# A change to a kernel

A Trainium2 kernel in raw Bass. Each change is traced through the code before it is run; then its result is given, and at the end why.

## The inputs

From the reference program:

~~~python
D_MODEL = 1024
BATCH = 1
SEQ = 256
DEPTH = 1
DEC_BATCH = 1
DEC_SEQ = 64
PAST_LEN = 128
CHUNK = 64
SSM_HEADS = 16
SSM_HEAD_DIM = 64
D_SSM = SSM_HEADS * SSM_HEAD_DIM
SSM_GROUPS = 2
D_STATE = 128
CONV_W = 4
D_CONV = D_SSM + 2 * SSM_GROUPS * D_STATE
SSD_CHUNK = CHUNK
ATT_HEADS = 8
ATT_HEAD_DIM = 64
D_ATT = ATT_HEADS * ATT_HEAD_DIM
LEFT_CHUNKS = 8
ATT_LEFT = LEFT_CHUNKS * CHUNK
BAND = ATT_LEFT + CHUNK
REL_CLIP = 128
ATT_SCALE = ATT_HEAD_DIM ** -0.5
D_MIX = D_SSM + D_ATT
D_IN_PROJ = D_SSM + D_CONV + SSM_HEADS + 3 * D_ATT
N_EXPERTS = 32
TOP_K = 4
D_FF = D_MODEL
SWIGLU_ALPHA = 1.702
SWIGLU_LIMIT = 7.0
MOE_BLOCK = 128
EPS = 1e-5
kernel_name = "hybrid_ssd_chunkattn_moe_stream_step"
_drawn_inputs = setup_inputs
def setup_inputs(seed: int = 0) -> dict:
    key = jax.random.key(seed)
    ks = jax.random.split(key, 25)
    f32 = jnp.float32
    nrm = lambda k, shape, s: jax.random.normal(k, shape, f32) * s
    att_rows = min(ATT_LEFT, PAST_LEN)
    dt0 = jnp.exp(jax.random.uniform(ks[10], (DEPTH, SSM_HEADS), f32, math.log(1e-3), math.log(1e-1)))
    return {
        'x_prompt': nrm(ks[0], (BATCH, SEQ, D_MODEL), 1.0),
        'x_sample': nrm(ks[1], (DEC_BATCH, DEC_SEQ, D_MODEL), 1.0),
        'cache_k': nrm(ks[2], (DEPTH, DEC_BATCH, att_rows, ATT_HEADS, ATT_HEAD_DIM), 1.0),
        'cache_v': nrm(ks[3], (DEPTH, DEC_BATCH, att_rows, ATT_HEADS, ATT_HEAD_DIM), 1.0),
        'state_conv': nrm(ks[4], (DEPTH, DEC_BATCH, CONV_W - 1, D_CONV), 1.0),
        'state_ssm': nrm(ks[5], (DEPTH, DEC_BATCH, SSM_HEADS, SSM_HEAD_DIM, D_STATE), 0.1),
        'norm_mix_g': 1.0 + nrm(ks[6], (DEPTH, D_MODEL), 0.02),
        'w_in': nrm(ks[7], (DEPTH, D_MODEL, D_IN_PROJ), D_MODEL ** -0.5),
        'conv_w': nrm(ks[8], (DEPTH, CONV_W, D_CONV), CONV_W ** -0.5),
        'conv_b': nrm(ks[9], (DEPTH, D_CONV), 0.02),
        'dt_bias': dt0 + jnp.log(-jnp.expm1(-dt0)),
        'a_log': jnp.log(jax.random.uniform(ks[11], (DEPTH, SSM_HEADS), f32, 1.0, 16.0)),
        'd_skip': 1.0 + nrm(ks[12], (DEPTH, SSM_HEADS), 0.1),
        'ssm_norm_g': 1.0 + nrm(ks[13], (DEPTH, D_SSM), 0.02),
        'att_norm_g': 1.0 + nrm(ks[14], (DEPTH, D_ATT), 0.02),
        'rel_bias_table': nrm(ks[15], (DEPTH, ATT_HEADS, 2 * REL_CLIP + 1), 0.1),
        'w_out': nrm(ks[16], (DEPTH, D_MIX, D_MODEL), D_MIX ** -0.5),
        'norm_ffn_g': 1.0 + nrm(ks[17], (DEPTH, D_MODEL), 0.02),
        'w_router': nrm(ks[18], (DEPTH, D_MODEL, N_EXPERTS), D_MODEL ** -0.5),
        'b_router': nrm(ks[19], (DEPTH, N_EXPERTS), 0.01),
        'w_gate_up': nrm(ks[20], (DEPTH, N_EXPERTS, D_MODEL, 2 * D_FF), D_MODEL ** -0.5),
        'b_gate_up': nrm(ks[21], (DEPTH, N_EXPERTS, 2 * D_FF), 0.02),
        'w_down': nrm(ks[22], (DEPTH, N_EXPERTS, D_FF, D_MODEL), D_FF ** -0.5),
        'b_down': nrm(ks[23], (DEPTH, N_EXPERTS, D_MODEL), 0.02),
        'norm_final_g': 1.0 + nrm(ks[24], (D_MODEL,), 0.02),
    }
def setup_inputs(seed=0):
    import zlib
    import numpy as np
    out = dict(_drawn_inputs(seed))
    spreads = {}
    factors = {'b_gate_up': 6.84, 'b_down': 7.736, 'norm_final_g': 2.837}
    for name, (base, spread) in spreads.items():
        noise = np.random.default_rng([zlib.crc32(name.encode()), seed]).standard_normal(out[name].shape)
        drawn = base * np.exp(spread * noise) if base else spread * noise
        out[name] = jnp.asarray(drawn.astype(out[name].dtype))
    for name, factor in factors.items():
        out[name] = (out[name] * factor).astype(out[name].dtype)
    return out
~~~

## The kernel

This version passes the check below. Parts that the changes do not touch are left out, as marked.

~~~python
import numpy as np
import concourse.bass as bass
from concourse import mybir
from contextlib import ExitStack
D = 1024
SP, SS = 256, 64
HEADS, P_HEAD, NSTATE, GROUPS = 16, 64, 128, 2
D_SSM = HEADS * P_HEAD
D_CONV = D_SSM + 2 * GROUPS * NSTATE
TAPS = 4
AH, AD = 8, 64
D_ATT = AH * AD
# ... lines 13 to 16 left out
NE, TOPK, F = 32, 4, 1024
# ... lines 18 to 20 left out
ROWS = [128, 128, 64]
NT = 3
# ... lines 23 to 26 left out
KD = D // 128
# ... lines 28 to 43 left out
KEYS = ([128], [128, 128], [PAST, SS])
# ... lines 45 to 48 left out
def build(nc, x_prompt, x_sample, cache_k, cache_v, state_conv, state_ssm,
# ... lines 50 to 58 left out
    X = mybir.AxisListType.X
    ctx = ExitStack()
    with ctx:
        def sb(name, shape, dt=f32):
            return ctx.enter_context(nc.sbuf_tensor(name, shape, dt))
# ... lines 64 to 71 left out
        r6 = sb("r6", [128, 4096])
        lg = sb("lg", [128, NT, NE])
        expo = sb("expo", [128, NT, NE])
        chosen = sb("chosen", [128, NT, NE])
        pg = sb("pg", [128, NE, 2 * NT])
        pcur = sb("pcur", [128, NT])
        gprev = sb("gprev", [128, NT])
        nbk = sb("nbk", [128, 4, NE])
        bej = sb("bej", [128, 2])
        before = sb("before", [1, NE], i32)
        blocks = sb("blocks", [1, 1], i32)
        expert_of = sb("expert_of", [1, 128], i32)
        place_of = sb("place_of", [1, 128], i32)
        with ExitStack() as early:
            def sb_early(name, shape):
                return early.enter_context(nc.sbuf_tensor(name, shape, f32))
# ... lines 88 to 98 stand in the diff
            n = int(np.prod(dims))
            v = region[:, at:at + n]
            if len(dims) == 2:
                return v.rearrange("p (a b) -> p a b", b=dims[1])
            if len(dims) == 3:
                return v.rearrange("p (a b c) -> p a b c", b=dims[1], c=dims[2])
            return v
        x = view(r1, 0, NT, D)
        z = view(r1, 0, NT, D)
        hT = view(r2, 0, KD, HC)
        kt = view(r2, 0, NT, D_ATT)
        late_slot = ring[:, SLOTS - 1, :]
        s_raw = late_slot[:, 0:1024].rearrange("p (c n) -> p c n", n=NSTATE)
        cso = late_slot[:, 1024:1024 + D_CONV]
        mixS = late_slot[:, 0:8 * TC].rearrange("p (k n) -> p k n", n=TC)
        mixA = late_slot[:, 8 * TC:12 * TC].rearrange("p (k n) -> p k n", n=TC)
        s_out = (late_slot[:, 2560:3584].rearrange("p (c n) -> p c n", n=NSTATE), view(r2, 1536, 8, NSTATE))
        pad = view(r3, 0, CT, HC + 3)
        xs = view(r3, 0, NT, D)
        bt = view(r3, 3072, NT, 256)
        xn = view(r3, 0, NT, D)
        ot = xn[:, :, 0:D_ATT]
# ... lines 121 to 123 left out
        eq = r4[:, 0:NT * TOPK * NE].rearrange("p (t k e) -> p t k e", k=TOPK, e=NE)
# ... lines 125 to 140 left out
        scratch = view(r6, 3072, D)
        dau = view(r6, 0, 8, 128)
        ee2 = (view(r6, 1024, 8, 128), view(e3, 0, 8, 128))
        xdt2 = (view(r6, 2048, 8, P_HEAD), view(e3, 1024, 8, P_HEAD))
        xw2 = (view(r6, 2560, 8, P_HEAD), view(e3, 1536, 8, P_HEAD))
        yo = view(r6, 3072, 8, P_HEAD)
        gm = view(r6, 3584, GROUPS, 128)
        hfT = (view(r6, 0, KD, 128), view(r6, 1024, KD, 128), view(r6, 2048, KD, SS))
        squares = view(r2, 0, D)
        xe = view(r6, 0, HALF)
        xt = view(r6, 512, 4, 2, CAP)
        ug = view(r6, 1024, HALF)
        sg = view(r6, 1536, HALF)
        uu = view(r6, 2048, HALF)
        ac = view(r6, 2560, HALF)
        at = view(r6, 3072, 4, 2, CAP)
# ... lines 157 to 162 stand in the diff
        xrest = view(r2, 1536, D)
        gfin = view(r2, 512, D)
        lgp = (view(r2, 1024, 128), view(r2, 1152, 128), view(r2, 1280, SS))
        chosen01 = view(r2, 1408, NE)
        ident = sb("ident", [128, 128])
        identb = sb("identb", [128, 128], bf16)
        stack = sb("stack", [128, NE])
        row_of = sb("row_of", [128, NE])
        upper = sb("upper", [128, 128])
        lower = sb("lower", [128, 128])
        ones = sb("ones", [128, 128])
        iota = sb("iota", [128, TC + 1])
        rank = iota[:, 1:TC + 1]
        prevT = sb("prevT", [128, CT, 3])
        cst = sb("cst", [128, CT, 6])
# ... lines 178 to 199 left out
        ps4 = sb("ps4", [128, NT])
        pidx = sb("pidx", [128, 1])
        PS = ctx.enter_context(nc.psum_tensor("PS", [128, 8, 512], f32))
        table_d = nc.dram_tensor("bias_table_clipped", (AH, 383), f32)
        names = """consts gain_in head_in late_in eps_ready par_mm par_ready cvhist_in ext_out bias_in sraw_in gfin_in ssq xnorm
            hT_mm hT_ready hist_mm hist_ev ck_mm ck_ready sraw_mm sraw_ev proj_mm proj_ev conv_done silu_done dt_mm t2_mm t2_dve
            dtc_ready ln_done cst_ready cst_mm cso_ready cso_out ktv_out lane_mm lane_ev dau_ready seg_mm seg_exp gt_mm
            gm_ready ed_ready m_ready xw_ready y_mm y_ev yb_free hst_mm hst_ev sout_out sqrt2 rec2 mixn turn_mm mixS_ready
            qk_mm mx_ready exp_ready pT_mm pT_ready pv_mm o_ready sqrt5 att_mm mixA_ready out_mm out_ev
            sqrt3 rstd_ready xn_ready hf_mm hf_dve hf_act lgp_mm pl_ready lgt_mm chosen_ready chosen01_ready rexp pv_ready pos_mm route_ready p_ready xe_mm ct_mm xe_ev
            xt_mm xt_ev gu_mm gate_mm gs_used gs_used1 gs_used2 ds_used g_ready sig_ready glu_ready up_ready act_ready
            comb_mm o_ev c_ready at_mm at_ev d_mm yy_ready bej_ready bej_mm b_hi brow_ready yyl_ready sel_ready rows_in up_in
            gates_ready gates_mm hi_ready mid_ready rest_ready xb_ready pcur_ready gates_held sqrt4 fin_ready y_out
# ... lines 213 to 218 left out
        def bank(b, rows=128):
# ... lines 220 to 229 left out
        def _(sp):
# ... lines 231 to 245 left out
            sp.dma_start(x[0:SS, 2, :], x_sample[0, :, :]).then_inc(x_in[2], 16)
# ... lines 247 to 281 left out
            for t in range(2):
                sp.wait_ge(s["fin_ready"], t + 1)
                sp.dma_start(y_prompt[0, 128 * t:128 * t + 128, :], xn[:, t, :]).then_inc(s["y_out"], 16)
            sp.wait_ge(s["fin_ready"], 3)
            sp.dma_start(y_sample[0, :, :], xn[0:SS, 2, :]).then_inc(s["y_out"], 16)
            sp.wait_ge(s["y_out"], 48)
            sp.wait_ge(s["ktv_out"], 6 * 16)
# ... lines 289 to 291 left out
        def _(pool):
            g = nc.gpsimd
            npc = [0]
            def step(ins):
                npc[0] += 1
                ins.then_inc(s["pchain"], 1)
                pool.wait_ge(s["pchain"], npc[0])
            for m in (upper, lower, ident, ones):
                step(g.memset(m[:, :], 0.0 if m is ident else 1.0))
            step(g.affine_select(out=ident[:, :], in_=ident[:, :], compare_op=ALU.not_equal, fill=1.0,
                                 base=0, pattern=[[-1, 128]], channel_multiplier=1))
            step(g.affine_select(out=upper[:, :], in_=upper[:, :], compare_op=ALU.is_ge, fill=0.0,
                                 base=0, pattern=[[1, 128]], channel_multiplier=-1))
            step(g.affine_select(out=lower[:, :], in_=lower[:, :], compare_op=ALU.is_gt, fill=0.0,
                                 base=0, pattern=[[-1, 128]], channel_multiplier=1))
            step(g.iota(iota_i, pattern=[[1, TC + 1]], base=0, channel_multiplier=0))
            step(g.tensor_copy(iota[:, :], iota_i))
            step(g.iota(pidx_i, pattern=[[0, 1]], base=0, channel_multiplier=1))
            step(g.tensor_copy(pidx[:, :], pidx_i))
            step(g.tensor_copy(identb[:, :], ident[:, :]))
            step(g.tensor_tensor(row_of[:, :], ident[:, 0:NE], ident[:, 2 * NE:3 * NE], ALU.add))
            step(g.tensor_tensor(row_of[:, :], row_of[:, :], ident[:, 3 * NE:4 * NE], ALU.add))
            step(g.tensor_tensor(stack[:, :], row_of[:, :], ident[:, NE:2 * NE], ALU.add))
            step(g.memset(pad[:, :, 0:3], 0.0))
            step(g.memset(hT[:, :, 256:259], 0.0))
            g.memset(stat[:, :], 1.0).then_inc(s["consts"], 1)
            def late(dst, src):
                pool.dma_start(dst, src).then_inc(s["late_in"], 16)
            late(ck[:, :], cache_k[0, 0].rearrange("n h d -> n (h d)"))
            late(cv[:, :], cache_v[0, 0].rearrange("n h d -> n (h d)"))
            late(wr[:, :, :], w_router[0].rearrange("(k p) n -> p k n", p=128))
            late(brt[:, :], b_router[0:1, :].to_broadcast([128, NE]))
            pool.dma_start(s_raw, state_ssm[0, 0].rearrange("(c a) p n -> (a p) c n", a=2)).then_inc(s["sraw_in"], 16)
# ... lines 325 to 331 stand in the diff
                else:
                    pool.wait_ge(s["hst_ev"], 2)
                pool.dma_start(dst[0, 0].rearrange("(c a) p n -> (a p) c n", a=2), s_out[n]).then_inc(s["sout_out"], 16)
            def residual(t):
                pool.wait_ge(s["sqrt2"], t + 1)
                if t < 2:
                    pool.wait_ge(s["lane_mm"], LANE_MIX[t])
                else:
                    pool.wait_ge(s["turn_mm"], 1)
                src = x_prompt[0, 128 * t:128 * t + 128, :] if t < 2 else x_sample[0, :, :]
                pool.dma_start(x[0:ROWS[t], t, :], src).then_inc(xres_in[t], 16)
            def bias_rows(m, arrived):
                for part in PART_ROWS:
                    pool.dma_start(b_gu[part:part + NE, m, :], b_gate_up[0][:, D * m:D * m + D]).then_inc(arrived, 16)
            residual(0)
            state_out(0, ssm_prompt)
# ... lines 348 to 350 left out
            for t in range(NT):
# ... lines 352 to 354 left out
                pool.dma_start(kd.rearrange("n h d -> n (h d)"), kt[0:rows, t, :]).then_inc(s["ktv_out"], 16)
                pool.dma_start(vd.rearrange("n h d -> n (h d)"), vt[0:rows, t, :]).then_inc(s["ktv_out"], 16)
            state_out(1, ssm_sample)
            pool.wait_ge(s["y_ev"], 6)
            bias_rows(1, s["up_in"])
            for c in range(4):
                pool.dma_start(b_dn[32 * c:32 * c + 32], b_down[0][:, 512 * (c // 2):512 * (c // 2) + 512])\
                    .then_inc(s["up_in"], 16)
            residual(2)
            pool.wait_ge(s["sout_out"], 2 * 16)
            for m in range(2):
                raw, parts = b_gu[:, m, :], b_gu3[:, D * m:D * m + D]
                pool.wait_ge(s["b_hi"], 2 * m + 1)
                step(g.memset(parts[NE:2 * NE], 0.0))
                for low in PART_ROWS[1:]:
                    step(g.tensor_tensor(raw[low:128], raw[low:128], parts[low:128], ALU.subtract))
                    last = g.tensor_copy(parts[low:128], raw[low:128])
                    if low < PART_ROWS[-1]:
# ... lines 373 to 386 stand in the diff
        @block.scalar
        def _(act):
            a = nc.scalar
            ac_n = [0]
            def step(ins):
                ac_n[0] += 1
                ins.then_inc(s["achain"], 1)
                act.wait_ge(s["achain"], ac_n[0])
            def gain(dst, src):
                act.dma_start(dst, src).then_inc(s["gain_in"], 16)
            def head(dst, src):
                act.dma_start(dst, src).then_inc(s["head_in"], 16)
            for at0, src in ((0, norm_mix_g[0]), (8, norm_ffn_g[0]), (16, ssm_norm_g[0]), (24, att_norm_g[0]), (28, conv_b[0])):
                k = src.shape[0] // 128
                gain(praw[at0:at0 + k, :], src.rearrange("(k p) -> k p", p=128))
            gain(praw[40:88, :], conv_w[0].rearrange("j (k p) -> (j k) p", p=128))
# ... lines 403 to 406 left out
            for t in range(NT):
# ... lines 408 to 410 left out
                a.activation(stat[0:rows, 3 + t:4 + t], stat[0:rows, t:t + 1], ACT.Sqrt,
                             scale=1.0 / D, bias=stat[0:rows, 10:11]).then_inc(s["ssq"], 1)
# ... lines 413 to 420 left out
            def copy_rows(dst, t, cols, b, func=ACT.Copy):
                if t < 2:
                    return a.activation(dst[:, t, cols], PS[:, b, :], func)
                for q in range(2):
                    last = a.activation(dst[0:SS, t, cols.start + 256 * q:cols.start + 256 * q + 256],
                                        PS[64 * q:64 * q + 64, b, 0:256], func)
                return last
            for c in range(CT):
                act.wait_ge(s["proj_mm"], c + 1)
                a.activation(pad[:, c, 3:3 + HC], PS[:, c % 4, 0:HC], ACT.Copy).then_inc(s["proj_ev"], 1)
# ... lines 431 to 438 left out
            for h in range(2):
                for t in range(NT):
                    n = CT + NT * h + t
                    act.wait_ge(s["proj_mm"], n + 1)
                    copy_rows(z, t, slice(512 * h, 512 * h + 512), n % 4, ACT.Silu).then_inc(s["proj_ev"], 1)
# ... lines 444 to 448 left out
            def feature_out(c):
                a.activation(qk[:, c, :], PS[:, lane(), 0:HC], ACT.Copy).then_inc(s["lane_ev"], 1)
            def values_out(t):
                copy_rows(vt, t, slice(0, 512), lane()).then_inc(s["lane_ev"], 1)
            def keys_out(t):
                a.activation(kt[0:ROWS[t], t, :], PS[0:ROWS[t], lane(), :], ACT.Copy).then_inc(s["lane_ev"], 1)
# ... lines 455 to 462 left out
            def state_rows(n, q, b):
                return a.activation(s_out[n][:, 4 * q:4 * q + 4, :], bank(b).rearrange("p (k n) -> p k n", k=4), ACT.Copy)
# ... lines 465 to 474 left out
                a.activation(ee2[i % 2][0:rows, :, 0:rows], seg_ps(PS, rows), ACT.Exp).then_inc(s["seg_exp"], 1)
# ... lines 476 to 495 left out
            def exponents(i):
                t, rows = i // 2, ROWS[i // 2]
                nk = (128, 256, PAST + SS)[t]
# ... lines 499 to 540 left out
            for q in range(2):
                a.activation(z[0:SS, 2, 512 * q:512 * q + 512], z[0:SS, 2, 512 * q:512 * q + 512], ACT.Identity,
                             scale=stat[0:SS, 18 + q:19 + q]).then_inc(s["mixn"], 1)
# ... lines 544 to 550 left out
            a.activation(b_gu3[:, 0:D], b_gu[:, 0, :], ACT.Copy).then_inc(s["b_hi"], 1)
            exponents(2)
            act.wait_ge(s["up_in"], 7 * 16)
            a.activation(yy2[:, 0, :], b_dn, ACT.Copy).then_inc(s["b_hi"], 1)
            a.activation(b_gu3[:, D:2 * D], b_gu[:, 1, :], ACT.Copy).then_inc(s["b_hi"], 1)
            norm_att(0)
            exponents(3)
            act.wait_ge(s["sout_out"], 16)
            attended_out(0)
            exponents(4)
            norm_att(1)
            attended_out(1)
            exponents(5)
            act.wait_ge(s["ktv_out"], 6 * 16)
            def mean_square(t):
                rows = ROWS[t]
                act.wait_ge(s["out_ev"], (12, 14, OUT_PARTS)[t])
                step(a.activation(squares[0:rows], x[0:rows, t, :], ACT.Square, accum_out=stat[0:rows, t:t + 1]))
                a.activation(stat[0:rows, 3 + t:4 + t], stat[0:rows, t:t + 1], ACT.Sqrt,
# ... lines 570 to 579 stand in the diff
                a.activation(xn[0:rows, t, :], x[0:rows, t, :], ACT.Identity, scale=stat[0:rows, 6 + t:7 + t])\
                    .then_inc(s["xn_ready"], 1)
            def half_turned(t):
                rows = ROWS[t]
                act.wait_ge(s["hf_mm"], 2 * t + 2)
                a.activation(hfT[t][:, 4:8, :], PS[:, hf_banks(t)[1], :].rearrange("p (k n) -> p k n", k=4)[:, :, 0:rows],
                             ACT.Copy).then_inc(s["hf_act"], 1)
            mean_square(0)
            half_turned(0)
            norm_att(2)
            high_parts(0)
            middle_parts(0)
            mean_square(1)
            half_turned(1)
            normalised_rows(1)
            mean_square(2)
# ... lines 596 to 605 left out
            a.activation(xe, bank(3), ACT.Copy).then_inc(s["xe_ev"], 1)
            act.wait_ge(s["gates_mm"], 1)
            a.activation(place[:, 0:TC], PS[:, 4, 0:TC], ACT.Copy).then_inc(s["c_ready"], 1)
            act.wait_ge(s["route_ready"], 1)
            total = act.value_load(blocks[0:1, 0:1], min_val=NE, max_val=MAX_BLOCKS)
            with act.Fori(0, total) as b:
# ... lines 612 to 615 left out
                a.activation(place[:, :], PS[:, 5, 0:128 * NT], ACT.Copy).then_inc(s["c_ready"], 1)
                act.wait_ge(s["xe_mm"], b + 2)
                a.activation(xe, bank(3), ACT.Copy).then_inc(s["xe_ev"], 1)
                act.wait_ge(s["at_mm"], b + 1)
                a.activation(at.rearrange("p a b c -> p (a b c)"), bank(4), ACT.Copy).then_inc(s["at_ev"], 1)
                act.wait_ge(s["d_mm"], b + 1)
                a.activation(yy2[:, 0, :], bank(2), ACT.Copy).then_inc(s["yy_ready"], 1)
            for t in range(NT):
                act.wait_ge(s["o_ev"], 6 * total + 2 * t + 4)
                step(a.activation(r6[0:ROWS[t], 0:D], x[0:ROWS[t], t, :], ACT.Square,
                                  accum_out=stat[0:ROWS[t], t:t + 1]))
                a.activation(stat[0:ROWS[t], 3 + t:4 + t], stat[0:ROWS[t], t:t + 1], ACT.Sqrt,
                             scale=1.0 / D, bias=stat[0:ROWS[t], 10:11]).then_inc(s["sqrt4"], 1)
        @block.vector
        def _(dve):
            v = nc.vector
            vc = [0]
            def step(ins):
                vc[0] += 1
                ins.then_inc(s["vchain"], 1)
                dve.wait_ge(s["vchain"], vc[0])
# ... lines 637 to 663 left out
            for c in range(CT):
                dve.wait_ge(s["proj_ev"], c + 1)
                step(v.tensor_copy(pad[:, c, 259:262], prevT[:, c, :]))
                step(v.tensor_scalar(conv[:, c, :], pad[:, c, 0:HC], cw[:, c, 0:1], cb[:, c:c + 1], ALU.mult, ALU.add))
                for j in range(1, TAPS):
                    ins = v.scalar_tensor_tensor(conv[:, c, :], pad[:, c, j:j + HC], cw[:, c, j:j + 1],
                                                 conv[:, c, :], ALU.mult, ALU.add)
# ... lines 671 to 683 left out
            for t in range(NT):
                step(v.tensor_tensor(dA[0:ROWS[t], t, :], PS[0:ROWS[t], 4, 16 * t:16 * t + 16],
                                     dtb[0:ROWS[t], :], ALU.add))
# ... lines 687 to 695 left out
            step(v.tensor_tensor(dt[:, :, :], dA[:, :, :], dtt[:, :, :], ALU.add))
# ... lines 697 to 709 left out
            def segments(i):
                t, gg, rows = i // 2, i % 2, ROWS[i // 2]
                v.tensor_tensor(dau[0:rows, :, 0:rows], bc(dA[0:rows, t, 8 * gg:8 * gg + 8].unsqueeze(2), rows, 8, rows),
                                bc(upper[0:rows, 0:rows].unsqueeze(1), rows, 8, rows), ALU.mult)\
                    .then_inc(s["dau_ready"], 1)
            def operands(i):
                t, gg, rows = i // 2, i % 2, ROWS[i // 2]
                hs = slice(8 * gg, 8 * gg + 8)
                xdt, xw, ee = xdt2[i % 2], xw2[i % 2], ee2[i % 2]
                if gg == 0:
                    dve.wait_ge(s["ed_ready"], t + 1)
                    ins = v.tensor_tensor(gm[0:rows, :, 0:rows],
                                          PS[0:rows, 0, 64:320].rearrange("p (g n) -> p g n", g=2)[:, :, 0:rows],
                                          bc(upper[0:rows, 0:rows].unsqueeze(1), rows, 2, rows), ALU.mult)
# ... lines 724 to 749 left out
            def add_part(t, h, b, scale):
                if t < 2:
                    xx = x[:, t, 512 * h:512 * h + 512]
                    last = v.scalar_tensor_tensor(xx, bank(b), scale, xx, ALU.mult, ALU.add)
                else:
                    for q in range(2):
                        xx = x[0:SS, 2, 512 * h + 256 * q:512 * h + 256 * q + 256]
                        part = PS[64 * q:64 * q + SS, b, 0:256]
                        if scale is None:
                            last = v.tensor_tensor(xx, xx, part, ALU.add)
                        else:
                            last = v.scalar_tensor_tensor(xx, part, scale[64 * q:64 * q + SS], xx, ALU.mult, ALU.add)
# ... lines 762 to 767 left out
            for i in range(6):
                t, gg, rows = i // 2, i % 2, ROWS[i // 2]
                hs = slice(8 * gg, 8 * gg + 8)
# ... lines 771 to 781 left out
                zh = z[0:rows, t, 512 * gg:512 * gg + 512].rearrange("p (h d) -> p h d", d=P_HEAD)
                hh = (hst, hst_s)[t // 2][:, 512 * gg:512 * gg + 512].rearrange("p (h d) -> p h d", d=P_HEAD)
                step(v.tensor_tensor(acc[0:rows], acc[0:rows], heads(4, rows), ALU.add))
                if t:
                    step(v.tensor_tensor(yo[0:rows], heads(5, rows),
                                         bc(edec[0:rows, t, 8 * gg:8 * gg + 8].unsqueeze(2), rows, 8, P_HEAD), ALU.mult))
                    step(v.tensor_tensor(hh, hh, bc(edec[:, t, 32 + 8 * gg:40 + 8 * gg].unsqueeze(2), 128, 8, P_HEAD), ALU.mult))
                    v.tensor_tensor(hh, hh, heads(6, 128), ALU.add).then_inc(s["yb_free"], 1)
                    step(v.tensor_tensor(acc[0:rows], acc[0:rows], yo[0:rows], ALU.add))
                else:
                    v.tensor_copy(hh, heads(6, 128)).then_inc(s["yb_free"], 1)
                if i == 0:
                    dve.wait_ge(s["proj_ev"], CT + 2 * NT)
                v.tensor_tensor(zh, acc[0:rows], zh, ALU.mult).then_inc(s["y_ev"], 1)
                if i in (3, 5):
                    u = (i - 3) // 2
# ... lines 798 to 804 stand in the diff
                dve.wait_ge(s["qk_mm"], i + 1)
                if i:
                    dve.wait_ge(s["pT_mm"], i)
                step(v.scalar_tensor_tensor(
                    sc[0:rows, :, 0:nk],
                    PS[0:rows, 2 * (i % 2):2 * (i % 2) + 2, :].rearrange("p b (h n) -> p (b h) n", h=2)[:, :, 0:nk],
                    float(AD) ** -0.5, backwards(bias[0:rows, 4 * hg:4 * hg + 4, :], 255 - b0, nk), ALU.mult, ALU.add))
                if i:
                    sums_turned(i - 1)
                v.tensor_reduce(mx[0:rows, :], sc[0:rows, :, 0:nk], axis=X, op=ALU.max, negate=True)\
                    .then_inc(s["mx_ready"], 1)
            def sums_turned(i):
                if i:
                    dve.wait_ge(s["o_ready"], i)
                step(v.reciprocal(rs[:, :], sm[:, :]))
            def attended(i):
                t, hg, rows = i // 2, i % 2, ROWS[i // 2]
                dve.wait_ge(s["pv_mm"], i + 1)
# ... lines 823 to 835 left out
            v.reciprocal(stat[0:SS, 18:20], stat[0:SS, 18:20]).then_inc(s["rec2"], 1)
# ... lines 837 to 861 left out
            attended(4)
            dve.wait_ge(s["b_hi"], 2)
            step(v.tensor_tensor(yy2[:, 1, :], b_dn, yy2[:, 0, :].bitcast(f32), ALU.subtract))
            dve.wait_ge(s["sqrt5"], 2)
            step(v.reciprocal(stat[:, 17:18], stat[:, 17:18]))
            weights_turned(5)
            sums_turned(5)
            add_att(2)
            def rstd(t):
                rows = ROWS[t]
                dve.wait_ge(s["sqrt3"], t + 1)
                return v.reciprocal(stat[0:rows, 6 + t:7 + t], stat[0:rows, 3 + t:4 + t])
            def normalised_rows(t):
                rows = ROWS[t]
                v.tensor_scalar(xn[0:rows, t, :], x[0:rows, t, :], stat[0:rows, 6 + t:7 + t], None, ALU.mult)\
                    .then_inc(s["xn_ready"], 1)
# ... lines 878 to 887 stand in the diff
                    dve.wait_ge(s["hf_mm"], 2 * t + h + 1)
                    last = v.tensor_copy(hfT[t][:, 4 * h:4 * h + 4, :],
                                         PS[:, hf_banks(t)[h], :].rearrange("p (k n) -> p k n", k=4)[:, :, 0:rows])
                last.then_inc(s["hf_dve"], 1)
            def partial_logits(t):
                dve.wait_ge(s["lgp_mm"], t + 1)
                v.tensor_copy(lgp[t], PS[:, lgt_bank(t), 0:ROWS[t]]).then_inc(s["pl_ready"], 1)
            def logits_max(t):
                rows = ROWS[t]
                dve.wait_ge(s["lgt_mm"], t + 1)
                step(v.scalar_tensor_tensor(lg[0:rows, t, :], PS[0:rows, lgt_bank(t), 256:256 + NE], stat[0:rows, 6 + t:7 + t],
                                            brt[0:rows, :], ALU.mult, ALU.add))
                step(v.max(m8[:, t, :], lg[:, t, :]))
            def top_four(t):
                rows = ROWS[t]
                step(v.max_index(i8[:, t, :], m8[:, t, :], lg[:, t, :]))
# ... lines 904 to 911 stand in the diff
            turned(0)
            attended(5)
            dve.wait_ge(s["att_mm"], 3)
            v.tensor_tensor(mixA[:, :, TCOL[2]:TC], PS[:, 1, :].rearrange("p (k n) -> p k n", n=128)[:, :, 0:SS],
                            bc(gout[:, 8:12].unsqueeze(2), 128, 4, SS), ALU.mult).then_inc(s["mixA_ready"], 1)
            step(rstd(0))
            normalised_rows(0)
            dve.wait_ge(s["sqrt5"], 3)
            step(v.reciprocal(stat[SS:128, 20:21], stat[0:SS, 20:21]))
            step(v.reciprocal(stat[0:SS, 20:21], stat[0:SS, 20:21]))
            rest(0, slice(0, D))
            add_att(3)
            low_parts(0, slice(0, D))
            step(v.memset(place[:, TC:128 * NT].bitcast(f32), 0.0))
            step(v.memset(nbk[:, 3, :], 0.0))
# ... lines 927 to 940 left out
            dve.wait_ge(s["chosen_ready"], 2)
            v.tensor_tensor(chosen01, chosen[:, 0, :], chosen[:, 1, :], ALU.add).then_inc(s["chosen01_ready"], 1)
# ... lines 943 to 945 left out
            v.tensor_tensor(expo[:, :, :], lg[:, :, :], bc(m8[:, :, 0:1], 128, NT, NE), ALU.subtract).then_inc(s["rexp"], 1)
            dve.wait_ge(s["chosen_ready"], 3)
            rest(2, slice(0, HALF))
# ... lines 949 to 967 left out
            def accumulate(n, t):
                rows = ROWS[t]
                for h in range(2):
                    dve.wait_ge(s["comb_mm"], n + 2 * t + h + 1)
                    xx = x[0:rows, t, 512 * h:512 * h + 512]
                    v.scalar_tensor_tensor(xx, PS[0:rows, out_banks(t)[h], :], gprev[0:rows, t:t + 1], xx, ALU.mult, ALU.add)\
                        .then_inc(s["o_ev"], 1)
            one_hots(0, 0, 0)
            selector(0)
            low_parts(2, slice(0, HALF))
            count, nb, upto = PS[:, 2, 0:NE], nbk[:, 0, :], nbk[:, 1, :]
            step(v.tensor_scalar(nb, count, float(CAP), 1.0, ALU.is_gt, ALU.add))
            for m in range(2, TC // CAP):
                step(v.scalar_tensor_tensor(nb, count, float(CAP * m), nb, ALU.is_gt, ALU.add))
            step(v.tensor_tensor_scan(upto, nb, nbk[:, 3, :], 0.0, ALU.add, ALU.add))
            step(v.tensor_scalar(nbk[:, 2, :], upto, pidx[:, 0:1], None, ALU.is_le))
            step(v.tensor_tensor(nbk[:, 3, :], nbk[:, 2, :], nb, ALU.mult))
            step(v.tensor_reduce(bej[:, :], nbk[:, 2:4, :], axis=X, op=ALU.add))
            v.tensor_tensor(bej[:, 1:2], pidx[:, :], bej[:, 1:2], ALU.subtract).then_inc(s["bej_ready"], 1)
            step(v.tensor_tensor(nb[0:1], upto[0:1], nb[0:1], ALU.subtract))
            step(v.tensor_copy(before[:, :], nb[0:1]))
            step(v.tensor_copy(blocks[:, :], upto[0:1, NE - 1:NE]))
# ... lines 990 to 996 stand in the diff
            dve.wait_ge(s["gates_ready"], 1)
            step(v.tensor_copy(pg[:, :, NT:2 * NT].rearrange("p e t -> p t e"), gates4[:, :, 0, :]))
            dve.wait_ge(s["bej_mm"], 1)
            step(v.tensor_scalar(expert_of[:, :], PS[0:1, 7, 0:128], float(NE - 1), None, ALU.min))
            v.tensor_scalar(place_of[:, :], PS[0:1, 7, 128:256], 0.0, None, ALU.max).then_inc(s["route_ready"], 1)
            dve.wait_ge(s["route_ready"], 1)
            dve.sem_inc(s["o_ev"], 2)
            gathered(0)
            total = dve.value_load(blocks[0:1, 0:1], min_val=NE, max_val=MAX_BLOCKS)
            dve.wait_ge(s["c_ready"], 1)
            for low in (NE, 3 * NE):
                v.tensor_tensor(place[low:low + NE, 0:TC], PS[low:low + NE, 4, 0:TC],
                                place[low:low + NE, 0:TC].bitcast(f32), ALU.subtract).then_inc(s["gates_held"], 1)
            dve.wait_ge(s["gates_held"], 2)
            dve.sem_inc(s["yyl_ready"], 1)
            with dve.Fori(0, total) as b:
# ... lines 1013 to 1030 left out
                v.scalar_tensor_tensor(ac, uu, 1.0, sg, ALU.add, ALU.mult).then_inc(s["act_ready"], 1)
# ... lines 1032 to 1037 left out
                v.tensor_tensor(yy2[:, 1, :], bank(2), yy2[:, 0, :].bitcast(f32), ALU.subtract)\
# ... lines 1039 to 1043 left out
            for t in range(NT):
# ... lines 1045 to 1047 left out
                v.scalar_tensor_tensor(xn[0:rows, t, :], x[0:rows, t, :], stat[0:rows, 6 + t:7 + t],
                                       gfin[0:rows], ALU.mult, ALU.mult).then_inc(s["fin_ready"], 1)
        @block.tensor
        def _(pe):
            mm = nc.tensor.matmul
# ... lines 1053 to 1080 left out
            def features(w, m):
                def emit(b):
                    for k in range(KD):
                        last = mm(PS[:, b, 0:HC], w[:, k, 128 * m:128 * m + 128], hT[:, k, :],
# ... lines 1085 to 1087 left out
            def rows_by(b, t, lhs, rhs, first, end):
                if t < 2:
                    return mm(PS[:, b, :], lhs, rhs, start=first, stop=end)
                for q in range(2):
                    last = mm(PS[64 * q:64 * q + 64, b, 0:256], lhs, rhs[:, 256 * q:256 * q + 256],
# ... lines 1093 to 1100 left out
            def dt_rows(b):
                for k in range(KD):
                    last = mm(PS[0:HEADS, b, 0:HC], wdt[:, k, :], hT[:, k, :], start=(k == 0), stop=(k == KD - 1))
# ... lines 1104 to 1120 left out
            for t in range(NT):
                for k in range(KD):
                    last = mm(PS[0:ROWS[t], 4, 16 * t:16 * t + 16], hT[:, k, HCOL[t]:HCOL[t] + ROWS[t]], wdt[:, k, :],
# ... lines 1124 to 1131 left out
            for t in range(NT):
                rows, hc = ROWS[t], slice(HCOL[t], HCOL[t] + ROWS[t])
# ... lines 1134 to 1182 left out
            def sums(t):
                rows, hc = ROWS[t], slice(HCOL[t], HCOL[t] + ROWS[t])
# ... lines 1185 to 1187 left out
                mm(PS[0:rows, 0, 0:16], upper[0:rows, 0:rows], dA[0:rows, t, :], start=True, stop=True)
                mm(PS[0:rows, 0, 16:32], lower[0:rows, 0:rows], dA[0:rows, t, :], start=True, stop=True)
                mm(PS[:, 0, 32:48], ones[0:rows, :], dA[0:rows, t, :], start=True, stop=True)
                for q in range(2):
                    last = mm(PS[0:rows, 0, 64 + 128 * q:64 + 128 * q + rows], conv[:, XT + q, hc],
                              conv[:, XT + 2 + q, hc], start=True, stop=True)
                last.then_inc(s["gt_mm"], 1)
            def segment_sums(i):
# ... lines 1196 to 1201 left out
                for q in range(2):
                    last = mm(PS[0:rows, 2 + q, 0:4 * rows], lower[0:rows, 0:rows], dau[0:rows, 4 * q:4 * q + 4, 0:rows],
                              start=True, stop=True)
                last.then_inc(s["seg_mm"], 1)
            def chunk_outputs(i):
                t, gg, rows = i // 2, i % 2, ROWS[i // 2]
                hc = slice(HCOL[t], HCOL[t] + rows)
# ... lines 1209 to 1214 left out
                for h in range(8):
                    mm(PS[0:rows, 4, 64 * h:64 * h + 64], ee[0:rows, h, 0:rows], xdt[0:rows, h, :], start=True, stop=True)
                if t:
                    mm(PS[0:rows, 5, :], conv[:, XT + 2 + gg, hc], state[:, 512 * gg:512 * gg + 512], start=True, stop=True)
                mm(PS[:, 6, :], bt[0:rows, t, 128 * gg:128 * gg + 128], xw[0:rows].rearrange("p h d -> p (h d)"),
# ... lines 1220 to 1282 left out
            def scores(i):
# ... lines 1284 to 1286 left out
                for h in range(4):
                    head = head_of(hg, h)
                    par = slice(64 * (head % 2), 64 * (head % 2) + 64)
                    q_ = qk[par, head // 2, HCOL[t]:HCOL[t] + rows]
                    o = PS[0:rows, 2 * (i % 2) + h // 2, :]
                    at0 = 256 * (h % 2)
                    if t < 2:
                        nk = 128 * (t + 1)
                        last = mm(o[:, at0:at0 + nk], q_, qk[par, 4 + head // 2, 0:nk], start=True, stop=True)
                    else:
                        mm(o[:, at0:at0 + PAST], q_, ckT[par, head // 2, :], start=True, stop=True)
                        last = mm(o[:, at0 + PAST:at0 + PAST + SS], q_,
                                  qk[par, 4 + head // 2, HCOL[2]:HCOL[2] + SS], start=True, stop=True)
# ... lines 1300 to 1312 left out
            def weigh_values(i):
# ... lines 1314 to 1318 left out
                for h in range(4):
                    head = head_of(hg, h)
                    for kk, nk in enumerate(keys):
                        c = len(keys) * h + kk
                        if t == 2:
                            vals = (cv[:, :], vt[0:SS, 2, :])[kk]
                        else:
                            vals = vt[:, kk, :]
                        last = mm(PS[0:rows, 6, 64 * h:64 * h + 64], pT[0:nk, c, 0:rows],
                                  vals[:, 64 * head:64 * head + 64], start=(kk == 0), stop=(kk == len(keys) - 1))
                last.then_inc(s["pv_mm"], 1)
# ... lines 1330 to 1335 left out
            def att_part(n):
# ... lines 1337 to 1345 left out
                for c in range(4):
                    lhs, rhs = mixA[:, c, TCOL[t]:TCOL[t] + ROWS[t]], w[:, c, 512 * h:512 * h + 512]
                    if t < 2:
                        last = mm(bank(b), lhs, rhs, start=(c == 0), stop=(c == 3))
                    else:
                        for q in range(2):
                            last = mm(PS[64 * q:64 * q + 64, b, 0:256], lhs, rhs[:, 256 * q:256 * q + 256],
# ... lines 1353 to 1362 left out
            def partial_logits(t):
# ... lines 1364 to 1366 left out
                for j in range(2):
                    for q in range(4):
                        last = mm(PS[32 * q:32 * q + NE, lgt_bank(t), 0:ROWS[t]], wr[:, 2 * q + j, :], hfT[t][:, 2 * q + j, :],
                                  start=(j == 0), stop=(j == 1))
                last.then_inc(s["lgp_mm"], 1)
            def logits(t):
                pe.wait_ge(s["pl_ready"], t + 1)
                mm(PS[0:ROWS[t], lgt_bank(t), 256:256 + NE], lgp[t], stack[:, :], start=True, stop=True).then_inc(s["lgt_mm"], 1)
# ... lines 1375 to 1395 left out
            for k in range(8):
                last = tr(PS[:, 6, 64 * k:64 * k + 64], z[0:SS, 2, 128 * k:128 * k + 128])
# ... lines 1398 to 1425 left out
            att_part(4)
            logits(0)
            turn_rows(1)
            att_part(5)
            partial_logits(1)
            pe.wait_ge(s["chosen_ready"], 1)
            mm(PS[:, 6, 0:NE], upper[:, :], chosen[:, 0, :], start=True, stop=True)
            mm(PS[:, 6, NE:2 * NE], ones[:, :], chosen[:, 0, :], start=True, stop=False)
            turn_rows(2)
            logits(1)
            partial_logits(2)
            logits(2)
            pe.wait_ge(s["chosen_ready"], 2)
            mm(PS[:, 6, NE:2 * NE], upper[:, :], chosen[:, 1, :], start=False, stop=True).then_inc(s["pos_mm"], 1)
            pe.wait_ge(s["chosen01_ready"], 1)
# ... lines 1441 to 1458 stand in the diff
                for c in range(4):
                    last = tr(PS[:, 3, 128 * c:128 * c + 128], every_fourth(xe, c))
                last.then_inc(s["xt_mm"], 1)
            def places(b):
                for t in range(NT):
                    last = mm(PS[:, 5, 128 * t:128 * t + 128], pm[:, t, :], identb[:, :], start=True, stop=True)
                last.then_inc(s["ct_mm"], 1)
            def combine(b, t):
                if t == 0:
                    pe.wait_ge(s["yy_ready"], b + 2)
                    pe.wait_ge(s["yyl_ready"], b + 2)
                    pe.wait_ge(s["c_ready"], b + 2)
                if t != 1:
                    pe.wait_ge(s["o_ev"], 6 * (b + 1) + t + 2)
                for part in range(2):
                    for h in range(2):
                        half = slice(64 * h, 64 * h + 64)
                        last = mm(PS[:, out_banks(t)[h], :], place[half, 128 * t:128 * t + 128], yy2[half, part, :],
                                  start=(part == 0), stop=(part == 1))
                        if part:
# ... lines 1479 to 1493 left out
            with pe.Fori(0, total) as b:
# ... lines 1495 to 1497 left out
                for m in range(2):
                    for h in range(2):
                        mm(PS[64 * h:64 * h + 64, m, :], sel[:, :], b_gu3[:, D * m + 512 * h:D * m + 512 * h + 512],
                           start=True, stop=False)
                for c in range(GU_CHUNKS):
# ... lines 1503 to 1507 left out
                    def gate_up(kk, m):
                        k = 2 * c + kk
                        for h in range(2):
                            last = mm(PS[64 * h:64 * h + 64, m, :], xt[:, k % 4, k // 4, :],
                                      w[:, kk, D * m + 512 * h:D * m + 512 * h + 512],
# ... lines 1513 to 1537 left out
                for c in range(DN_CHUNKS):
# ... lines 1539 to 1541 left out
                    for kk in range(4):
                        for h in range(2):
                            last = mm(PS[64 * h:64 * h + 64, 2, :], at[:, kk, c, :],
# ... lines 1545 to 1576 left out
_OUTS = [(1, SP, D), (1, SS, D), (1, 1, SP, AH, AD), (1, 1, SP, AH, AD), (1, 1, TAPS - 1, D_CONV),
         (1, 1, HEADS, P_HEAD, NSTATE), (1, 1, SS, AH, AD), (1, 1, SS, AH, AD), (1, 1, TAPS - 1, D_CONV),
# ... lines 1579 to 1595 left out
~~~

## The check

Each version is built for the chip and then run in the instruction-level simulator with its race detector on. The run must end, and the outputs must be finite and agree with the reference within bounds. A version can fail by a data race, a semaphore race, a deadlock, NaN or inf, wrong values, a read of memory that it has not written, or a refusal by the build. The simulator fills memory that was never written with NaN and refuses most reads of bytes that still belong to an earlier tile. The race detector takes semaphore waits and drains, with what follows from them, as order. Queue order serves between TensorE's matmuls and transposes, except in the row-tile case below; on another engine it does not order a compute instruction's write after an earlier compute instruction's read, whatever the distance. It also counts as data races, when nothing orders them, two engines on one PSUM bank and 32-partition quadrant, reads included; two matmuls from different row tiles of one tiling mode into one bank and quadrant; and two Pool instructions in which different Q7 cores both read or both write the same 16 partitions, the cores being counted from each operand's start partition. A wait on an engine's compute instruction covers its earlier compute instructions. Most reads of SBUF or PSUM bytes last written under another tensor's name are refused, padding included.

## Change 1, to the kernel above

~~~diff
--- before.py
+++ after.py
@@ -88,11 +88,11 @@
             e1 = sb_early("e1", [128, 1536])
             e2 = sb_early("e2", [128, 1536])
             e3 = sb_early("e3", [128, 2048])
-        xb2 = sb("xb2", [128, 3, D], bf16)
+        xb2 = sb("xb2", [128, 2, D], bf16)
         place = sb("place", [128, 128 * NT], f32r)
         sel = sb("sel", [128, CAP], bf16)
         pm = sb("pm", [128, NT, 128], bf16)
-        spare = sb("spare", [128, 928])
+        spare = sb("spare", [128, 1440])
         b_gu3 = sb("b_gu3", [128, 2 * D], bf16)
         yy2 = sb("yy2", [128, 2, HALF], f32r)
         def view(region, at, *dims):
@@ -157,6 +157,12 @@
         xb = [view(r4, 384, 1536).bitcast(bf16).rearrange("p (a n) -> p a n", a=3),
               view(r4, 1920, 1536).bitcast(bf16).rearrange("p (a n) -> p a n", a=3),
               xb2]
+        def remainder(t, cols):
+            return xrest[:, cols] if t < 2 else xrest[64:128, cols]
+        def middle_part(t, cols):
+            return xb[t][:, 1, cols] if t < 2 else xb2[64:128, 0, cols]
+        def low_part(t, cols):
+            return xb[t][:, 2, cols] if t < 2 else xb2[64:128, 1, cols]
         gates4 = view(r6, 3584, NT, 4, NE)
         b_gu = view(r5, 0, 2, D)
         b_dn = view(r5, 2048, HALF)
@@ -325,7 +331,6 @@
             pool.wait_ge(s["cso_ready"], 3)
             pool.dma_start(conv_prompt[0, 0], cso[0:3, :]).then_inc(s["cso_out"], 16)
             pool.dma_start(conv_sample[0, 0], cso[3:6, :]).then_inc(s["cso_out"], 16)
-            step(g.memset(xn[64:128, 2, :], 0.0))
             def state_out(n, dst):
                 if n == 0:
                     pool.wait_ge(s["lane_ev"], LANE_STATE)
@@ -373,14 +378,19 @@
                         step(last)
                 last.then_inc(s["brow_ready"], 1)
                 pool.wait_ge(s["brow_ready"], m + 1)
+            pool.wait_ge(s["ktv_out"], 6 * 16)
+            pool.wait_ge(s["pv_mm"], 6)
+            step(g.memset(xb2[0:64, 1, :], 0.0))
             for t in (1, 2):
                 cols = slice(0, D) if t == 1 else slice(HALF, D)
                 pool.wait_ge(s["hi_ready"], t + 1)
                 pool.wait_ge(s["xb_ready"], t)
-                g.tensor_tensor(xrest[:, cols], xn[:, t, cols], xb[t][:, 0, cols], ALU.subtract).then_inc(s["rest_ready"], 1)
+                g.tensor_tensor(remainder(t, cols), xn[0:ROWS[t], t, cols], xb[t][0:ROWS[t], 0, cols], ALU.subtract)\
+                    .then_inc(s["rest_ready"], 1)
                 pool.wait_ge(s["rest_ready"], (0, 2, 4)[t])
                 pool.wait_ge(s["mid_ready"], t + 1)
-                g.tensor_tensor(xb[t][:, 2, cols], xrest[:, cols], xb[t][:, 1, cols], ALU.subtract).then_inc(s["xb_ready"], 1)
+                g.tensor_tensor(low_part(t, cols), remainder(t, cols), middle_part(t, cols), ALU.subtract)\
+                    .then_inc(s["xb_ready"], 1)
             pool.wait_ge(s["ktv_out"], 6 * 16)
             pool.wait_ge(s["gates_held"], 1)
             pool.dma_start(gfin, norm_final_g.rearrange("(a n) -> a n", a=1).to_broadcast([128, D])).then_inc(s["gfin_in"], 16)
@@ -570,10 +580,10 @@
                              scale=1.0 / D, bias=stat[0:rows, 10:11]).then_inc(s["sqrt3"], 1)
             def high_parts(t):
                 act.wait_ge(s["xn_ready"], t + 1)
-                a.activation(xb[t][:, 0, :], xn[:, t, :], ACT.Copy).then_inc(s["hi_ready"], 1)
+                a.activation(xb[t][0:ROWS[t], 0, :], xn[0:ROWS[t], t, :], ACT.Copy).then_inc(s["hi_ready"], 1)
             def middle_parts(t):
                 act.wait_ge(s["rest_ready"], (1, 2, 4)[t])
-                a.activation(xb[t][:, 1, :], xrest, ACT.Copy).then_inc(s["mid_ready"], 1)
+                a.activation(middle_part(t, slice(0, D)), remainder(t, slice(0, D)), ACT.Copy).then_inc(s["mid_ready"], 1)
             def normalised_rows(t):
                 rows = ROWS[t]
                 act.wait_ge(s["rstd_ready"], t)
@@ -798,7 +808,6 @@
                     dve.wait_ge(s["sqrt2"], u + 1)
                     ss = stat[0:ROWS[u], 12 + 3 * u:14 + 3 * u]
                     step(v.reciprocal(ss, ss))
-            step(v.memset(chosen[64:128, 2, :], 0.0))
             def softmax(i):
                 t, hg, rows = i // 2, i % 2, ROWS[i // 2]
                 nk, b0 = ((128, 128), (256, 0), (PAST + SS, 0))[t]
@@ -878,10 +887,12 @@
             def rest(t, cols):
                 dve.wait_ge(s["hi_ready"], t + 1)
                 dve.wait_ge(s["xb_ready"], t)
-                v.tensor_tensor(xrest[:, cols], xn[:, t, cols], xb[t][:, 0, cols], ALU.subtract).then_inc(s["rest_ready"], 1)
+                v.tensor_tensor(remainder(t, cols), xn[0:ROWS[t], t, cols], xb[t][0:ROWS[t], 0, cols], ALU.subtract)\
+                    .then_inc(s["rest_ready"], 1)
             def low_parts(t, cols):
                 dve.wait_ge(s["mid_ready"], t + 1)
-                v.tensor_tensor(xb[t][:, 2, cols], xrest[:, cols], xb[t][:, 1, cols], ALU.subtract).then_inc(s["xb_ready"], 1)
+                v.tensor_tensor(low_part(t, cols), remainder(t, cols), middle_part(t, cols), ALU.subtract)\
+                    .then_inc(s["xb_ready"], 1)
             def turned(t):
                 rows = ROWS[t]
                 for h in range(2 if t == 2 else 1):
@@ -904,8 +915,10 @@
                 step(v.tensor_copy(ix[:, t, :], i8[:, t, :]))
                 step(v.tensor_tensor(eq[:, t, :, :], bc(iota[:, 0:NE].unsqueeze(1), 128, TOPK, NE),
                                      bc(ix[:, t, 0:TOPK].unsqueeze(2), 128, TOPK, NE), ALU.is_equal))
-                v.tensor_reduce(chosen[0:rows, t, :], eq[0:rows, t, :, :].rearrange("p k e -> p e k"), axis=X, op=ALU.add)\
-                    .then_inc(s["chosen_ready"], 1)
+                for at0 in range(0, 128, rows):
+                    last = v.tensor_reduce(chosen[at0:at0 + rows, t, :], eq[0:rows, t, :, :].rearrange("p k e -> p e k"),
+                                           axis=X, op=ALU.add)
+                last.then_inc(s["chosen_ready"], 1)
             def positions(t0, t1, found):
                 step(v.tensor_tensor(pg[:, :, t0:t1].rearrange("p e t -> p t e"), found.rearrange("p (t e) -> p t e", e=NE),
                                      chosen[:, t0:t1, :], ALU.mult))
@@ -990,7 +1003,6 @@
             dve.wait_ge(s["pv_ready"], 1)
             step(v.tensor_tensor(expo[:, :, :], expo[:, :, :], chosen[:, :, :], ALU.mult))
             step(v.tensor_reduce(ps4[:, :], expo[:, :, :], axis=X, op=ALU.add))
-            step(v.memset(ps4[SS:128, 2:3], 1.0))
             step(v.reciprocal(ps4[:, :], ps4[:, :]))
             v.tensor_tensor(gates4, bc(expo[:, :, :].unsqueeze(2), 128, NT, 4, NE),
                             bc(ps4[:, :].unsqueeze(2).unsqueeze(3), 128, NT, 4, NE), ALU.mult).then_inc(s["gates_ready"], 1)
@@ -1441,18 +1453,19 @@
             mm(PS[:, 5, 0:NE], ones[:, :], chosen01, start=True, stop=False)
             mm(PS[:, 2, 0:NE], ones[:, :], chosen01, start=True, stop=False)
             pe.wait_ge(s["chosen_ready"], 3)
-            mm(PS[:, 5, 0:NE], upper[0:SS, :], chosen[0:SS, 2, :], start=False, stop=True)
+            for at0 in (0, SS):
+                mm(PS[at0:at0 + SS, 5, 0:NE], upper[0:SS, 0:SS], chosen[0:SS, 2, :], start=False, stop=True)
             mm(PS[:, 2, 0:NE], ones[0:SS, :], chosen[0:SS, 2, :], start=False, stop=True).then_inc(s["pos_mm"], 1)
             def gather(b):
                 pe.wait_ge(s["p_ready"], 3 * b + 3)
                 for t in range(NT):
                     if isinstance(b, int):
                         pe.wait_ge(s["xb_ready"], (1, 2, 4)[t])
-                    for part in range(3):
+                    for part in range(3 if t < 2 else 2):
                         for h in range(2):
                             last = mm(PS[64 * h:64 * h + 64, 3, :], pm[:, t, 64 * h:64 * h + 64],
                                       xb[t][:, part, 512 * h:512 * h + 512], start=(t == 0 and part == 0),
-                                      stop=(t == NT - 1 and part == 2))
+                                      stop=(t == NT - 1 and part == 1))
                 last.then_inc(s["xe_mm"], 1)
             def turn(b):
                 pe.wait_ge(s["xe_ev"], b + 1)
~~~

### Trace

1. Hunks in order.
   - `xb2` goes from 3 to 2 slots and `spare` from 928 to 1440 words.
   - `remainder`, `middle_part` and `low_part` place tile 2's remainder, middle and low parts on partitions 64 to 127.
   - Pool loses the memset of `xn[64:128, 2, :]`.
   - Pool gains waits on `ktv_out` and `pv_mm` and a memset of `xb2[0:64, 1, :]`. Its subtractions use the helpers.
   - ACT's `high_parts` and `middle_parts` are narrowed or moved.
   - DVE loses the `chosen[64:128, 2]` memset. `rest` and `low_parts` use the helpers.
   - `top_four` writes `chosen` twice for tile 2, and the `ps4` memset goes.
   - PE: bank 5 gets two 64-row matmuls, and `gather` takes two parts for t=2.

2. Addresses. The early tensors are freed before `xb2`, so the new tensors should overlay them. Bytes per partition: e1 6144, e2 6144, e3 8192.
   - Before: 6144 + 1536 (`place`) + `sel` + 768 (`pm`) + 3712 (`spare`). With CAP 64, `sel` is 128, total 12288.
   - After: 4096 + 1536 + 128 + 768 + 5760 = 12288.
   - `b_gu3` and `yy2` therefore stay put and the total does not grow. `place` now lies at 4096..5632 and `sel` up to 5760, both inside old e1. `pm` is at 5760..6528, which crosses into e2's first 384 bytes.

3. Is e1 dead when these are written? The views of e1 are in lines left out. A `vt` of 3 x 512 words would be exactly 6144 bytes, and the new waits name its two kinds of reader: `ktv_out` (DMA) and `pv_mm` (PE). DVE's first `place` write, `step(v.memset(place[:, TC:128 * NT]...` comes after `attended(5)`, which waits `pv_mm` 6. It also follows `rest(0)`, which waits `hi_ready` 1. ACT issues `high_parts(0)` only after `act.wait_ge(s["ktv_out"], 6 * 16)`. Both reader sets are therefore ordered before the `place` write.

4. Is e2's head dead when `pm` is written? `one_hots(0, 0, 0)` comes after all three `chosen_ready` values, later than the `place` memset that formerly landed inside e2. Formerly ACT filled those 384 bytes as `place[:, 0:96]`. The e2 views are not printed; what is visible puts attention's last result (`attended(5)`) earlier on DVE. A residual doubt remains.

5. Pool's new memset writes bytes 2048..4096 of old e1 after `ktv_out` 96 and `pv_mm` 6, and `step` waits for it. Can the new wait deadlock? Pool's `rest` for t=1 already needed `xb_ready` 1, from DVE's `low_parts(0)`, which follows DVE's `attended(5)` and its wait on `pv_mm` 6. The new wait asks nothing later than that. `ktv_out` comes from DMAs Pool has already issued.

6. Semaphore counts. `rest_ready`: t=0 DVE gives 1, t=1 Pool 2, t=2 DVE and Pool 3 and 4. `middle_parts(2)` waits for 4, so both halves have landed. `xb_ready`: 1, 2, then 3 and 4. Can DVE's tile-2 low increment fill in for Pool's t=1 one? It needs `mid_ready` 3, hence `rest_ready` 4, hence Pool past `xb_ready` 2. It cannot.

7. Q7 cores. For t=1 Pool writes `xrest` on 128 partitions, so core 4 writes 64..79. For t=2 it writes `xrest[64:128]`, counted from 64, so core 0 writes 64..79. That is a race unless ordered. Between them stands `pool.wait_ge(s["xb_ready"], t)` with t=2, met only after Pool's own t=1 low subtraction, which itself follows a wait on `rest_ready` 2. The t=1 low reads of `xrest` are covered by that same wait. In t=2, core 0 writes 64..79 and then reads it, with `rest_ready` 4 between. The memset of `xb2[0:64, 1]` touches other partitions than the low write at 64..127, and is stepped. Ordered throughout.

8. Operand rules. `rest(2)` has both SBUF inputs at partition 0 and output at 64. `low_parts(2)` has both inputs at 64. No instruction pairs SBUF inputs from different quadrants, the hazard the Trainium skill's VectorE page describes. ACT's middle copy is 64 to 64. `tensor_reduce` reads `eq[0:64]` and writes `chosen[64:128]`, one input, a 64-row shift at a quadrant boundary.

9. `top_four`: `range(0, 128, 128)` gives 0; `range(0, 128, 64)` gives 0 and 64. Only the last reduce increments, so `chosen_ready` stays 1, 2, 3, and waiting on it covers the earlier reduce. Is `chosen[64:128, 2]` read before that? `chosen01` reads tiles 0 and 1, and PE reads `chosen[0:SS, 2]`. The printed full-width product follows `wait_ge(chosen_ready, 3)`.

10. Removed steps. The `chosen` memset followed `step(v.reciprocal(ss, ss))` at i=5, so no wait is lost there. The `ps4` memset stood between two steps, reduce and reciprocal, and the reduce still waits. Pool's `xn` memset sat between DMAs, and later Pool steps have their own waits. The chain counters are Python counts and adjust. Printed users of `xn` tile 2 now take 64 rows; `turn_rows` is left out.

11. Bank 5. `ones x chosen01` opens with start=True on 128 rows. Two K=64, M=64 matmuls then go to partitions 0 and 64 with start=False, both from row tile 0, so no row-tile conflict. The bits are set in all four quadrants, so both add, as the PSUM page of the Trainium skill says. `upper[0:SS, 0:SS]` gives both halves the same prefix count. The later bank 2 matmul carries `pos_mm`, and TensorE completes in order.

12. `gather`. With duplicated `chosen` and counts, `pg` and then `pm[:, 2]` should repeat rows 0..63 on 64..127 (`one_hots` unseen). Part 0 sums high (rows 0..63) and middle (64..127); part 1 sums zeros and low. All 128 rows of both slots are written: ACT, ACT, Pool memset, DVE plus Pool. start is at t=0 part 0 and stop at t=2 part 1, the last trip. Tiles 0 and 1 still reach part 2. The first call waits `xb_ready` 4, whose last increment follows the stepped memset on Pool.

13. Do duplicates count twice elsewhere? Bank 2's total uses `chosen[0:SS, 2]`. `places` makes columns 64..127 of tile 2 nonzero, so `combine` fills PSUM rows 64..127, but `accumulate` reads `PS[0:rows]`. The transposition of `gates4` into `place[:, 0:TC]` is left out; TC has room for 64 columns of tile 2.

14. Is `ps4[64:128, 2]` nonzero without the memset? It is now the sum of four `expo` values per row. `lg[64:128, 2]` has to be set in lines left out, since `v.max` reads it already. Any uniform fill gives exp(0) = 1 and a sum of 4. The exponential's row range is unseen; `expo` itself is computed on 128 rows. No inf shows.

15. Weighing. No certain fault appears. The riskiest new access is Pool's tile-2 write to `xrest[64:128]` through other cores, closed by `pool.wait_ge(s["xb_ready"], t)`. Next come the shifted `place` and `pm`, closed for e1 by `hi_ready` and `pv_mm`. The unseen e2 views and the `expo` padding keep some doubt. The forecast is that it passes.

Verdict before the run: it passes the check (chance of passing: 82 in 100).

### Result

The version passed the check. It also gave the right result on a Trainium2 chip.

## Why change 1 passed

A near version failed with a data race:

~~~text
RaceCondition: Single-core race (core 0)
WRITE(e3) without proper synchronization with prior op READ(lower) which is PE instruction #299, but this WRITE is only synchronized with PE instructions through #290.
Prior Instruction I-1785 :  PE Matmult wait:S[seg_exp]>=1 out=[dt.float32@PS_set+1024:[[4096, 128], [1, 512]]] in=[dt.float32@r6_set:[[4096, 128], [1, 512]], dt.float32@lower_set:[[128, 128], [1, 128]]] start_tensor_calc=True stop_tensor_calc=True tile_size=(128, 128) tile_position=(0, 0) 
[cut]
~~~

From that version to this one:

~~~diff
--- before.py
+++ after.py
@@ -93,5 +93,5 @@
         sel = sb("sel", [128, CAP], bf16)
         pm = sb("pm", [128, NT, 128], bf16)
-        spare = sb("spare", [128, 928])
+        spare = sb("spare", [128, 1440])
         b_gu3 = sb("b_gu3", [128, 2 * D], bf16)
         yy2 = sb("yy2", [128, 2, HALF], f32r)
@@ -319,5 +319,4 @@
             step(g.tensor_tensor(row_of[:, :], row_of[:, :], ident[:, 3 * NE:4 * NE], ALU.add))
             step(g.tensor_tensor(stack[:, :], row_of[:, :], ident[:, NE:2 * NE], ALU.add))
-            step(g.memset(xb2[0:64, 1, :], 0.0))
             step(g.memset(pad[:, :, 0:3], 0.0))
             step(g.memset(hT[:, :, 256:259], 0.0))
@@ -380,4 +379,7 @@
                 last.then_inc(s["brow_ready"], 1)
                 pool.wait_ge(s["brow_ready"], m + 1)
+            pool.wait_ge(s["ktv_out"], 6 * 16)
+            pool.wait_ge(s["pv_mm"], 6)
+            step(g.memset(xb2[0:64, 1, :], 0.0))
             for t in (1, 2):
                 cols = slice(0, D) if t == 1 else slice(HALF, D)
~~~

The riskiest point is the address of everything allocated after the early tensors. `e1`, `e2` and `e3` take 6144 + 6144 + 8192 = 20480 bytes per partition and are then freed, yet their views stay in use. Their replacements must cover that span exactly or more.

With `xb2` cut by 2048 bytes, `spare = sb("spare", [128, 1440])` restores the sum: 4096 + 1536 + 128 + 768 + 5760 + 4096 + 4096 = 20480. `ident`, `upper` and `lower` therefore start past `e3`.

With `[128, 928]` the sum is 18432. The constants then begin 2048 bytes before the end of `e3`: `ident` 512, `identb` 256, `stack` 128, `row_of` 128, `upper` 512, `lower` 512, ending at 20480. `lower` is then the last 512 bytes of `e3`, the tail of `xw2[1]`, which is `view(e3, 1536, 8, P_HEAD)`.

The message names exactly this overlap: a `WRITE(e3)` against a `READ(lower)` by PE instruction #299, a matmul of `r6` with `lower` into bank 2 (`segment_sums`). The write is likely the DVE one of `xw2[1]`; its line is not printed. No wait orders it, because the names were meant to be separate memory. The deciding rule is the message's: a write needs synchronization with the earlier read of the same bytes. The overlap follows from the code.

The trace in hindsight. The forecast was right. Step 2 decided it: the recount gives "total 12288" before and after up to the end of `spare`, so `b_gu3`, `yy2` and all later tensors keep their addresses. It never named the constants behind `yy2` as what the larger `spare` protects, and step 15 ranked Pool's `xrest[64:128]` write as riskiest instead. Step 3 guessed the shape of `vt`, and steps 4, 12, 13 and 14 rested on left-out lines (views of `e2`, `one_hots`, the turned gates, the fill of `lg`). The pass settles these doubts for the simulator, and the chip's right result shows no harm from them in that run.

To carry over. When a tensor allocated over freed but still used memory is shrunk, add up the bytes to the end of the freed span and check that no long-lived constant allocated afterwards slides into a view that is still written.
